# A change to a kernel

A Trainium2 kernel in raw Bass. Each change is traced through the code before it is run; then its result is given, and at the end why.

## The inputs

From the reference program:

~~~python
D_MODEL = 1024
BATCH = 1
SEQ = 256
DEPTH = 1
GRID_W = 64
CTX_LEN = 256
MIX_W = D_MODEL
F_GROUPS = 4
F_DIM = D_MODEL // 8
FOURIER_W = F_GROUPS * F_DIM
GDN_HEADS = 4
GDN_DK = D_MODEL // 8
GDN_DV = D_MODEL // 8
QK_W = GDN_HEADS * GDN_DK
V_W = GDN_HEADS * GDN_DV
IN_W = FOURIER_W + 2 * QK_W + 2 * V_W + 4 * GDN_HEADS
SHORT_CONV = 3
CHUNK = 64
D_FF = ((8 * D_MODEL // 3 + 127) // 128) * 128
EPS = 1e-6
DEPTH_2 = 2
N_MIXERS = 2
N_LAYERS_A = (DEPTH_2 + 1) // 2
N_LAYERS_B = DEPTH_2 // 2
PLE_DIM = 256
CONV_A_WIDTH = 3
D_RNN = D_MODEL
LRU_BLOCK = 256
N_LRU_BLOCKS = D_RNN // LRU_BLOCK
CONV_B_WIDTH = 4
RG_C = 8.0
N_GROUPS = 4
EXPERTS_PER_GROUP = 8
N_EXPERTS = N_GROUPS * EXPERTS_PER_GROUP
TOP_K = 2
D_EXPERT = 512
ROUTE_BLOCK = 128
_drawn_inputs = setup_inputs
def setup_inputs(seed=0):
    out = dict(first_inputs(seed))
    for name, value in second_inputs(seed + 1).items():
        if name != "x":
            out[name + "_2"] = value
    return out
def setup_inputs(seed=0):
    import zlib
    import numpy as np
    out = dict(_drawn_inputs(seed))
    spreads = {}
    factors = {'b_rgate_b_2': 59.177,
     'b_igate_b_2': 31.412,
     'b_router_group_2': 5.198,
     'b_router_expert_2': 4.119,
     'norm_ple_2': 3.757,
     'b_ple_gate_2': 31.043}
    for name, (base, spread) in spreads.items():
        noise = np.random.default_rng([zlib.crc32(name.encode()), seed]).standard_normal(out[name].shape)
        drawn = base * np.exp(spread * noise) if base else spread * noise
        out[name] = __import__('jax').numpy.asarray(drawn.astype(out[name].dtype))
    for name, factor in factors.items():
        out[name] = (out[name] * factor).astype(out[name].dtype)
    return out
~~~

## The kernel

This version passes the check below. Parts that the changes do not touch are left out, as marked.

~~~python
import math
import numpy as np
import concourse.bass as bass
from concourse import mybir
F32 = mybir.dt.float32
F32R = mybir.dt.float32r
I32 = mybir.dt.int32
U32 = mybir.dt.uint32
ALU = mybir.AluOpType
ACT = mybir.ActivationFunctionType
AX = mybir.AxisListType.X
P = 128
D = 1024
KT = D // P
# ... lines 15 to 25 left out
E = N_GROUPS * PER_GROUP
DE = 512
SLOTS = 64
PAIRS = E // 2
RING = 6
LOAD_SLOTS = 4
CHUNK = 4096
# ... lines 33 to 37 left out
def layout(items):
    at, out = 0, {}
    for name, n in items:
        out[name] = (at, n)
        at += n
    return out, at
PARAMS, PARAMS_N = layout([
# ... lines 45 to 50 left out
CONSTS, CONSTS_N = layout([
# ... lines 52 to 54 left out
FOURIER, FOURIER_N = layout([("cos_c", P), ("nsin_c", P), ("w_f", 4 * P), ("cos_l", 2 * SEQ), ("sin_l", 2 * SEQ)])
DENSE = [("ada0", 4, CHUNK), ("w_in", 5, CHUNK), ("fourier", 1, FOURIER_N), ("ada1", 4, CHUNK), ("ada2", 4, CHUNK), ("w_out", 2, CHUNK), ("w_up", 11, CHUNK),
         ("w_down", 8, FT * P), ("w_in_a", 6, CHUNK), ("w_out_a", 2, CHUNK), ("moe0", 0, 0), ("ple0", 2, CHUNK),
         ("ple_w0", 1, 2 * D), ("w_in_b", 4, CHUNK), ("gates", 2, CHUNK), ("w_out_b", 2, CHUNK), ("moe1", 0, 0),
         ("ple1", 2, CHUNK), ("ple_w1", 1, 2 * D)]
SPLIT = ("w_in", "w_out", "w_up", "w_down", "w_in_a", "w_out_a", "ple0", "w_in_b", "w_out_b", "ple1")
USES = [("ada0", 8), ("kv", 8), ("q", 2), ("z", 2), ("u", 2), ("dft_w", 2), ("vtok", 4), ("ktok", 4), ("dft_b", 4),
        ("ada1", 8), ("dft_y", 2), ("ada2", 8),
        ("w_out", 4), ("up", FT), ("down", 4), ("in_a", 12), ("out_a", 4), ("ple0", 8), ("in_b", 8), ("gates", 16),
        ("out_b", 4), ("ple1", 8)]
def plan():
    first, n, use, at = {}, 0, {}, 0
    for name, count, _ in DENSE:
        first[name] = n
        n += 6 * PAIRS if name.startswith("moe") else count
    for name, count in USES:
        use[name] = at
        at += count
    free = {}
    for stage in ("ada0", "ada1", "ada2"):
        for c in range(4):
            free[first[stage] + c] = ("dense_full", use[stage] + max(1, 2 * c))
    for c, last in enumerate((4, 8, 10, 12, 14)):
        free[first["w_in"] + c] = ("dense_full", use["kv"] + last)
    free[first["fourier"]] = ("dense_full", use["dft_y"] + 2)
    for stage, users, per, n_chunks in (("w_out", "w_out", 2, 2), ("w_up", "up", 2, 11), ("w_in_a", "in_a", 2, 6),
                                        ("w_out_a", "out_a", 2, 2), ("w_in_b", "in_b", 2, 4), ("w_out_b", "out_b", 2, 2)):
        for c in range(n_chunks):
            free[first[stage] + c] = ("dense_full", use[users] + per * (c + 1))
    for c in range(4):
        free[first["w_down"] + 2 * c] = ("down_half", c + 1)
        free[first["w_down"] + 2 * c + 1] = ("dense_full", use["down"] + c + 1)
    for c in range(2):
        free[first["gates"] + c] = ("dense_full", use["gates"] + 16)
    for layer in range(2):
# ... lines 90 to 98 stand in the diff
                  (first["w_up"], 1): ("vn_mm", 8), (first["w_up"] + 1, 2): ("o_mm", 4),
                  (first["w_out"] + 1, LOAD_SLOTS): ("vn_mm", 8)}
    for name, count, _ in DENSE:
        moe = name.startswith("moe")
        for c in range(6 if moe else count):
            n = first[name] + c
            if moe:
                r = c
            elif name == "fourier":
                r = RING - 1
            elif name in ("ada1", "ada2"):
                r = (c + (1 if name == "ada1" else 2)) % (LOAD_SLOTS - 1)
            elif name == "w_out":
                r, turn = (LOAD_SLOTS - 1, 0)[c], 1
# ... lines 113 to 121 stand in the diff
                high_slot[n], high_after[n] = r, held_until.get((n, r), until.get(r))
                until[r] = free[n]
                splits.append(n)
    by_dve = [(first[name] + c, half) for name, chunks in (
        ("w_in", (3, 4)), ("w_out", (1,)), ("w_up", (1,)), ("w_in_a", range(1, 6)), ("w_out_a", range(2)), ("ple0", (1,)),
        ("w_in_b", range(4)), ("w_out_b", range(2)), ("ple1", (1,))) for c in chunks for half in range(2)]
    by_dve += [(first["w_down"] + c, 0) for c in range(2, 8)] + [(first["w_in_a"], 0)]
    low_done, made = {}, {"w_low": 0, "w_low_dve": 0}
    for n in splits:
        for half in range(2):
            name = "w_low_dve" if (n, half) in by_dve else "w_low"
            made[name] += 1
            low_done[n, half] = (name, made[name])
    return first, use, free, slot, arrival, load_after, splits, high_slot, high_after, low_done
FIRST, USE, FREE, SLOT, ARRIVAL, LOAD_AFTER, SPLITS, HIGH_SLOT, HIGH_AFTER, LOW_DONE = plan()
WORK, WORK_N = layout([
    ("kc", 2048), ("vc", 2048), ("qc", 1024), ("ktok", 2048), ("vtok", 2048), ("zs", 1024), ("cat", 2048),
    ("S", 1024), ("oT", 1024), ("masks", 1152), ("dtmp", 4096), ("small", 328),
])
EGK_ORDER = (2, 3, 4, 6, 5, 7)
SEMAPHORES = [
# ... lines 143 to 153 left out
    "onehot", "onehot_w", "gather_mm", "xg_act", "xg_dve", "gate_mm", "up_mm", "sg_sb", "hh_sb", "t_mm", "ht_sb",
    "down_mm", "y_high", "y_low", "pwt_mm", "chosen", "slot_w", "scat_mm", "scat_add", "moe_done",
    "lru_log", "lru_exp", "lru_var", "lru_sqrt", "lru_h", "fin_ready",
    "down_half", "w_high", "w_low", "w_low_dve", "x_high", "prod_ready", "y_ready", "cat_gated", "lru_mul", "lru_high",
] + [f"slot_full{r}" for r in range(RING)] + ["odd_full0", "odd_full1"] + [f"dense_free{b}" for b in range(BANKS)] \
  + [f"ov_{what}{layer}" for layer in range(2) for what in ("full", "gu", "sg", "hh", "t", "ht", "down", "add")]
def build(nc, t):
    S = {name: nc.alloc_semaphore(name) for name in SEMAPHORES}
    rounded = {}
    def both_ways(name, shape):
        tensor = nc.alloc_sbuf_tensor(name, shape, F32)
        at = nc.sbuf_base - 4 * int(np.prod(shape[1:]))
        rounded[tensor.name] = nc.alloc_sbuf_tensor_at(f"{name}_rounded", shape, F32R, offset=at)
# ... lines 167 to 169 left out
    ring = [both_ways(f"ring{r}", [P, CHUNK]) for r in range(RING)]
    bank = [nc.alloc_psum_tensor(f"bank{b}", [P, 512], F32) for b in range(8)]
# ... lines 172 to 180 left out
    def par(name, a=0, size=None):
        at, n = PARAMS[name]
        return params[:, at + a:at + (n if size is None else a + size)]
    def con(name):
        at, n = CONSTS[name]
        return consts[:, at:at + n]
    def wk(name, size=None, off=0):
        at, n = WORK[name]
        return work[:, at + off:at + off + (size or n)]
    def flat(at, n):
        assert at + n <= WORK_N
        return work[:, at:at + n]
# ... lines 193 to 209 left out
    tmat = grouped(ring[LOAD_SLOTS][:])
    blocks, solved, half_u, half_v = (ring[LOAD_SLOTS - 1][:, 1024 * i:1024 * i + 1024] for i in range(4))
    half_u, half_v = grouped(half_u), grouped(half_v)
    side = wk("oT").rearrange("p (u h t) -> p u h t", u=4, h=HEADS)
    p5, p6 = grouped(ring[1][:, 3072:4096]), grouped(ring[2][:, 0:2048])
    vnew = ring[2][:, 2048:3072].rearrange("p (d h t) -> p d h t", d=2, h=HEADS)
    kd, wt = (ring[i][:, 0:3072].rearrange("p (e h t) -> p e h t", e=6, h=HEADS) for i in range(2))
# ... lines 217 to 237 left out
    fo_b = ring[RING - 1][:, FOURIER_N:FOURIER_N + 2048].rearrange("p (x u g e) -> p x u g e", x=2, u=2, g=4)
# ... lines 239 to 269 left out
    def rt(at, n):
        return flat(6728 + at, NH * n).rearrange("p (u c) -> p u c", u=NH)
# ... lines 272 to 284 left out
    odd = [flat(8192 + CHUNK * x, CHUNK) for x in range(2)]
    pT = flat(16384, 1024).rearrange("p (l k t) -> p l k t", l=2, k=2)
    def arrived(eng, n):
        eng.wait_ge(S[f"slot_full{SLOT[n]}"], ARRIVAL[n])
        return ring[SLOT[n]]
    def parts_of(n):
        size = FT * P if FIRST["w_down"] <= n < FIRST["w_down"] + 8 else CHUNK
        return (0, size // 2), (size // 2, size)
    def released(eng, n):
        eng.wait_ge(S[f"dense_free{n % BANKS}"], n // BANKS + 1)
    ctx_block = nc.Block()
    block = ctx_block.__enter__()
    @block.sync
    def _(sp):
        def load(n, src, size):
            if LOAD_AFTER[n]:
                sem, value = LOAD_AFTER[n]
                sp.wait_ge(S[sem], value)
            sp.dma_start(ring[SLOT[n]][:, 0:size], src).then_inc(S[f"slot_full{SLOT[n]}"], 16)
        sp.dma_start(ctxT, t["ctx"]).then_inc(S["ctx_load"], 16)
        sp.dma_start(hT[:], t["x"]).then_inc(S["x_load"], 16)
        seen = 0
        for name, count, size in DENSE:
            base = FIRST[name]
            if not name.startswith("moe"):
                for c in range(count):
                    load(base + c, t["dense"][seen + c][:, 0:size], size)
                seen += count
# ... lines 313 to 343 stand in the diff
            sp.wait_ge(S["route_ready"], layer + 1)
            over = sp.value_load(flag[0:1, 0:1], min_val=0, max_val=1)
            with sp.If(over > 0):
                gate, up = (t[w][layer].rearrange("e (j p) f -> e p j f", p=P) for w in ("w_gate", "w_up"))
                down = t["w_down"][layer].rearrange("e (j p) f -> e p j f", p=P)
                with sp.Fori(0, E) as e:
                    sp.wait_ge(S[f"ov_down{layer}"], e * 2 + 1)
                    for c, (w, k) in enumerate(((gate, KT), (up, KT), (down, 4))):
                        sp.dma_start(ring[c][:].rearrange("p (j f) -> p j f", j=k), w[e]).then_inc(S[f"ov_full{layer}"], 16)
                sp.wait_ge(S[f"ov_down{layer}"], 2 * E + 1)
                sp.nop()
        sp.wait_ge(S["fin_ready"], 1)
        sp.dma_start(t["out"], yT).then_inc(S["out_store"], 16)
        sp.wait_ge(S["out_store"], 16)
    @block.tensor
    def _(pe):
        mm = nc.tensor.matmul
        count = {}
        def signal(ins, name):
            ins.then_inc(S[name], 1)
            count[name] = count.get(name, 0) + 1
            return count[name]
        def dense(n, tiles):
            if n >= BANKS:
                released(pe, n - BANKS)
            for a, b, products in tiles:
                for k, (w, x) in enumerate(products):
                    last = mm(bank[n % BANKS][:, a:b], w, x, start=k == 0, stop=k == len(products) - 1)
            assert signal(last, "dense_full") == n + 1
        def split_product(out, chunk, tile, x, k, n_k=KT, width=512):
            at = k * width + tile * P
            for j, (r, part) in enumerate(((HIGH_SLOT[chunk], 0), (HIGH_SLOT[chunk], 1), (SLOT[chunk], 0))):
                last = mm(out, rv(ring[r][:, at:at + P]), rv(x[part][k]), start=k == 0 and j == 0,
                          stop=k == n_k - 1 and j == 2)
            return last
        def split_arrived(chunk, k, n_k=KT):
            if k in (0, n_k // 2):
                name, value = LOW_DONE[chunk, 0 if k == 0 else 1]
                pe.wait_ge(S[name], value)
        def dense_split(use, tiles, x, ready=None, n_k=KT, width=512):
# ... lines 384 to 386 left out
            for i, (chunk, tile) in enumerate(tiles):
# ... lines 388 to 417 left out
        def projection(stage, chunk, uses, x, ready, summed=False):
            def tiles(b):
                return USE[stage] + b, [(FIRST[chunk] + b // 2, (2 * b + i) % 4) for i in range(2)]
# ... lines 421 to 425 left out
        def sum_squares(tiles=range(KT)):
            for k in tiles:
                if k % 2 == 0:
                    pe.wait_ge(S["sq_ready"], 4 * (count.get("norms", 0) + 1) + k // 2 + 1)
                last = mm(bank[4][:, 0:SEQ], ones, sq1[:, k], start=k == 0, stop=k == KT - 1)
            if tiles[-1] == KT - 1:
                signal(last, "ss_ready")
                count["norms"] = count.get("norms", 0) + 1
# ... lines 434 to 440 left out
        def ada_rows(part, m):
            n = USE[f"ada{part}"] + max(0, 2 * m - 1)
            w = arrived(pe, FIRST[f"ada{part}"] + m)
# ... lines 444 to 465 left out
        def ab_product(k):
            for j, (w, x) in enumerate(((0, 0), (0, 1), (1, 0))):
# ... lines 468 to 471 left out
        first_uses([(USE["kv"] + i, [(FIRST["w_in"], i)]) for i in range(2)], both, ("xn_ready", 1), ab_product)
        for i in range(2, 8):
            dense_split(USE["kv"] + i, [(FIRST["w_in"] + i // 4, i % 4)], both)
# ... lines 475 to 484 left out
        def four(stage, c):
            for b in range(2):
                dense_split(USE[stage] + b, [(FIRST["w_in"] + c, 2 * b + i) for i in range(2)], x_lat)
                if stage != "q":
                    for a in {("z", 0): (0, 1), ("z", 1): (2, 3), ("u", 0): (4, 5)}.get((stage, b), ()):
# ... lines 490 to 493 left out
        w_fourier = arrived(pe, FIRST["fourier"])
        def fo(name, a=0, n=None):
            at, size = FOURIER[name]
            return w_fourier[:, at + a:at + a + (n or size)]
        def token_major(stage, x):
            for u in range(4):
                s, half = u // 2, u % 2
                n = USE[stage] + u
                released(pe, n - BANKS)
                for h in range(HEADS):
                    last = nc.tensor.transpose(bank[n % BANKS][:, P * h:P * h + P], x[:, h, s, P * half:P * half + P], ident)
                assert signal(last, "dense_full") == n + 1
        for x, name in enumerate(("cos_c", "nsin_c")):
# ... lines 507 to 516 left out
        for i, m in enumerate((cums[0], cums[1], ones)):
# ... lines 518 to 574 left out
        def of_half(s, d=None):
            return [(i, u, h) for i in ((0, 1) if d is None else (d,)) for u in (2 * s, 2 * s + 1) for h in range(HEADS)]
        pe.wait_ge(S["solved"], 2)
        pe.wait_ge(S["att_ready"], 4)
        for s in range(2):
            for pair in range(2):
                first, second = slice(64 * pair, 64 * pair + 32), slice(64 * pair + 32, 64 * pair + 64)
                for i, (d, u, h) in enumerate(of_half(s)):
                    last = mm(bank[4 + 2 * s + pair][second, 32 * i:32 * i + 32], amat[first, d, u, h, second],
# ... lines 584 to 587 left out
        for s in range(2):
            for pair in range(2):
                pe.wait_ge(S[("p5_act", "p5_dve")[pair]], s + 1)
                first, second = slice(64 * pair, 64 * pair + 32), slice(64 * pair + 32, 64 * pair + 64)
                for i, (d, u, h) in enumerate(of_half(s)):
                    out = bank[2 * s + pair][:, 32 * i:32 * i + 32]
                    if pair == 1 or d == 0:
                        last = mm(out[first], p5[second, d, u, h], half_u[second, d, u, h], start=True, stop=True)
                    if pair == 0 or d == 1:
                        last = mm(out[second], half_u[second, d, u, h], p5[second, d, u, h], start=True, stop=True)
                signal(last, "p5x_mm")
        first, second = slice(0, 64), slice(64, 128)
        pe.wait_ge(S["diag_act"], 1)
        pe.wait_ge(S["diag_pool"], 1)
        for s in range(2):
            pe.wait_ge(S["p5x_act"], s + 1)
            pe.wait_ge(S["p5x_dve"], s + 1)
            for d in range(2):
                for i, (_, u, h) in enumerate(of_half(s, d)):
# ... lines 607 to 610 left out
        for s in range(2):
            for d in range(2):
                pe.wait_ge(S[("p6_act", "p6_dve")[d]], s + 1)
                for i, (_, u, h) in enumerate(of_half(s, d)):
# ... lines 615 to 686 left out
        projection("up", "w_up", FT, xparts, ready)
        for b in range(4):
            if b == 3:
                sum_squares(early)
            dense_split(USE["down"] + b, [(FIRST["w_down"] + 2 * b + i, 0) for i in range(2)],
# ... lines 692 to 696 left out
        def moe(layer):
# ... lines 698 to 703 left out
            for b in range(BANKS):
                released(pe, moe.last_use[layer] - b)
# ... lines 706 to 723 left out
            signal(mm(bank[5][:, 2 * E:3 * E], ones, m1, start=False, stop=True), "rank_mm")
            done, extra = layer * PAIRS, layer * (PAIRS + 1)
            def gather(i):
                pe.wait_ge(S["onehot"], i + extra + 1)
                for k in range(KT):
                    out = bank[2 + k // 4][:, P * (k % 4):P * (k % 4) + P]
                    for u in range(NH):
                        slots = rv(oneh[:, u].rearrange("p x s -> p (x s)"))
                        mm(out, rv(xtok_high[:, u, k]), slots, start=u == 0, stop=False)
                        last = mm(out, rv(xtok_low[:, u, k]), slots, start=False, stop=u == NH - 1)
                last.then_inc(S["gather_mm"], 1)
            def scatter(i):
                pe.wait_ge(S["y_low"], i + done + layer)
                pe.wait_ge(S["chosen"], i + done + layer)
                for q in range(4):
                    if q in (0, 3):
                        pe.wait_ge(S["scat_add"], (i - 1) * 4 + (1 if q == 3 else 0) + layer * (4 * PAIRS + 5) + 1)
                    b = bank[(5, 2, 3, 5)[q]]
                    for x in range(2):
                        at = P * (2 * q + x) % 512
                        rest = y_low[q // 2][:, at // SEQ, at % SEQ:at % SEQ + P]
# ... lines 745 to 772 stand in the diff
                pe.wait_ge(S["hh_sb"], i + 1 + done)
                for j in range(4):
                    last = nc.tensor.transpose(bank[4][:, P * j:P * j + P], hh[:, j:DE:4], ident)
                last.then_inc(S["t_mm"], 1)
                pe.wait_ge(S["xg_act"], i + extra + 2)
                pe.wait_ge(S["xg_dve"], i + extra + 2)
                scatter(i + 1)
                pe.wait_ge(S["ht_sb"], i + 1 + done)
                pe.wait_ge(S["onehot_w"], i + 1 + done)
# ... lines 782 to 794 stand in the diff
                experts(h, 1)
            scatter(PAIRS + 1)
            over = pe.value_load(flag[0:1, 0:1], min_val=0, max_val=1)
            with pe.If(over > 0):
                with pe.Fori(0, E) as e:
                    pe.wait_ge(S[f"ov_full{layer}"], e * 48 + 48)
                    for u in range(NH):
                        pe.wait_ge(S[f"ov_add{layer}"], e * 2 + u + 1)
                        for b in range(2):
                            for k in range(KT):
                                last = mm(bank[b][:], xnT[:, k, P * u:P * u + P], ring[b][:, 512 * k:512 * k + 512],
                                          start=k == 0, stop=k == KT - 1)
                        last.then_inc(S[f"ov_gu{layer}"], 1)
                        pe.wait_ge(S[f"ov_hh{layer}"], e * 2 + u + 1)
                        for j in range(4):
                            last = nc.tensor.transpose(bank[4][:, P * j:P * j + P], hh[:, P * j:P * j + P], ident)
                        last.then_inc(S[f"ov_t{layer}"], 1)
                        pe.wait_ge(S[f"ov_ht{layer}"], e * 2 + u + 1)
                        for f in range(KT):
                            out = bank[6 + f // 4][:, P * (f % 4):P * (f % 4) + P]
                            for j in range(4):
                                last = mm(out, ring[2][:, D * j + P * f:D * j + P * f + P], hidT[:, j],
# ... lines 817 to 821 left out
        def ple(layer):
            ready = norm_input()
            for b in range(4):
                chunk = FIRST[f"ple{layer}"] + b // 2
                dense_split(USE[f"ple{layer}"] + 2 * b, [(chunk, (2 * b + i) % 4) for i in range(2)], xparts,
                            None if b else ready)
                w = arrived(pe, FIRST[f"ple_w{layer}"])
# ... lines 829 to 832 left out
        moe.last_use = [USE["out_a"] + 3, USE["out_b"] + 3]
        moe(0)
# ... lines 835 to 839 left out
        wr, wi = (arrived(pe, FIRST["gates"] + x) for x in range(2))
        for d in range(2):
            for j in range(KT):
                at = [((d * 4 + j // 2) * 2 + k) * 256 + P * (j % 2) for k in range(2)]
                dense(USE["gates"] + KT * d + j, [
                    (SEQ * x, SEQ * x + SEQ, [(w[:, at[k]:at[k] + P], uu[:, 2 * (j // 2) + k]) for k in range(2)])
                    for x, w in enumerate((wr, wi))])
        projection("out_b", "w_out_b", 4, [[rr[d][:, k] for k in range(KT)] for d in (1, 0)], ("lru_h", 1), True)
        moe(1)
# ... lines 849 to 855 left out
    def _(act):
        count = {}
        def signal(ins, name):
            ins.then_inc(S[name], 1)
            count[name] = count.get(name, 0) + 1
# ... lines 861 to 863 left out
        def free(ins, use):
# ... lines 865 to 867 left out
        def root(source, out, scale, sem, name):
            act.wait_ge(S[sem], count.get(sem + "s", 0) + 1)
            count[sem + "s"] = count.get(sem + "s", 0) + 1
            after(act.activation(out, source, ACT.Ln, bias=con("eps"), scale=scale))
            signal(act.activation(out, out, ACT.Exp, scale=-0.5), name)
        def squares(src, waits):
            functions(LN_EXP)
            for i, (sem, value) in enumerate(waits):
                act.wait_ge(S[sem], value)
                signal(act.activation(sq1[:, 2 * i:2 * i + 2], src[:, 2 * i:2 * i + 2], ACT.Square), "sq_ready")
            root(bank[4][:, 0:SEQ], bank[5][:, 0:SEQ], 1.0 / D, "ss_ready", "rstd_ready")
        def split_next():
            n = SPLITS[count.get("splits", 0)]
            count["splits"] = count.get("splits", 0) + 1
            w = arrived(act, n)
            if HIGH_AFTER[n]:
                sem, value = HIGH_AFTER[n]
                act.wait_ge(S[sem], value)
            for a, b in parts_of(n):
                signal(act.activation(rv(ring[HIGH_SLOT[n]][:, a:b]), w[:, a:b], ACT.Copy), "w_high")
        def high(out, x):
            signal(act.activation(rv(out), x, ACT.Copy), "x_high")
        def scaled_input(at=None):
            first = count.get("scaled", KT)
            count["scaled"] = first + KT
            for k in range(KT + 1):
                if k < KT:
                    act.wait_ge(S["xn_scaled"], first + k + 1)
                    if at is None:
                        high(xh[:, k], xnT[:, k])
                        continue
                    signal(act.activation(xnT[:, k], xnT[:, k], ACT.Identity, bias=mod[:, at + k, 0:1]), "act_step")
                if k and at is not None:
# ... lines 901 to 905 left out
        def functions(name):
            if held.get("set") != name:
# ... lines 908 to 920 left out
        for i in range(4):
            pair = slice(2 * i, 2 * i + 2)
            act.activation(sq2[:, pair, 0], ctxT[:, pair], ACT.Square)
            signal(act.activation(sq2[:, pair, 1], hT[:, pair], ACT.Square), "sq_ready")
# ... lines 925 to 956 left out
        def to_sbuf(stage, b, out):
            full(USE[stage] + b)
            free(act.activation(out, bank[(USE[stage] + b) % BANKS][:], ACT.Copy), USE[stage] + b)
# ... lines 960 to 989 left out
        def ada_rows(part):
            for m in range(4):
# ... lines 992 to 995 left out
                free(act.activation(ada_row[:, m % 2], bank[n % BANKS][:], ACT.Copy), n)
# ... lines 997 to 1056 left out
        def rows(stage):
            functions(LN_EXP)
            for b in range(4):
                n = USE[stage] + b
                if stage == "down":
# ... lines 1062 to 1064 left out
                free(act.activation(yT[:, 2 * b:2 * b + 2], bank[n % BANKS][:], ACT.Copy), n)
                if b % 2 or stage == "down":
# ... lines 1067 to 1074 left out
        for f in range(FT):
            if f % 2:
                full(USE["up"] + f)
# ... lines 1078 to 1080 left out
            if f:
                released(act, USE["up"] + f - 1)
                high(prodh[:, f - 1], prod[:, f - 1])
        released(act, USE["up"] + FT - 1)
        high(prodh[:, FT - 1], prod[:, FT - 1])
        rows("down")
# ... lines 1087 to 1104 left out
        def moe(layer):
            squares(hT, uses_free(USE[("out_a", "out_b")[layer]]))
            act.wait_ge(S["lg_mm"], layer + 1)
            signal(act.activation(lgT[0:36, :], bank[7][0:36, 0:SEQ], ACT.Copy), "lg_sb")
            def tokens(m):
                act.wait_ge(S["tok_mm"], 4 * layer + m + 1)
                x = bank[m][:].rearrange("p (f k) -> p k f", k=KT)
                part = (slice(None), m // 2, slice(None), slice(64 * (m % 2), 64 * (m % 2) + 64))
                act.activation(xtok_low[part], x, ACT.Copy)
                signal(act.activation(rv(xtok_high[part]), x, ACT.Copy), "tok_sb")
            tokens(0)
            act.wait_ge(S["route_dve"], 2 * layer + 1)
            for u in range(NH):
                last = act.activation(rt(52, 4)[:, u], lg[:, u, 0:4], ACT.Exp, bias=rt(50, 1)[:, u], accum_out=rt(60, 1)[:, u])
            signal(last, "route_act")
            tokens(1)
            act.wait_ge(S["route_dve"], 2 * layer + 2)
            signal(act.activation(rt(190, 1), rt(188, 1), ACT.Exp), "route_act")
            tokens(2)
            tokens(3)
            done, extra = layer * PAIRS, layer * (PAIRS + 1)
            functions(SILU)
# ... lines 1127 to 1133 stand in the diff
                act.wait_ge(S["t_mm"], i + done + 1)
                act.activation(hidT, bank[4][:], ACT.Copy).then_inc(S["ht_sb"], 1)
                act.wait_ge(S["pwt_mm"], i + extra + 2)
                act.activation(weighed, bank[4][:, 0:SEQ], ACT.Identity, accum_out=slot_w).then_inc(S["slot_w"], 1)
                act.wait_ge(S["slot_w"], i + done + layer + 2)
                for half in range(2):
                    act.wait_ge(S["down_mm"], i * 2 + 2 * done + half + 1)
                    act.activation(rv(y_high[half]), bank[6 + half][:], ACT.Identity, scale=slot_w).then_inc(S["y_high"], 1)
            over = act.value_load(flag[0:1, 0:1], min_val=0, max_val=1)
            with act.If(over > 0):
                with act.Fori(0, E) as e:
                    for u in range(NH):
                        act.wait_ge(S[f"ov_gu{layer}"], e * 2 + u + 1)
                        act.activation(sg, bank[0][:], ACT.Silu).then_inc(S[f"ov_sg{layer}"], 1)
                        act.wait_ge(S[f"ov_t{layer}"], e * 2 + u + 1)
                        act.activation(hidT, bank[4][:], ACT.Copy).then_inc(S[f"ov_ht{layer}"], 1)
        def ple(layer):
            held.clear()
            functions(LN_EXP)
            split_next()
            squares(hT, [("moe_done", layer + 1)] * 4)
# ... lines 1155 to 1157 left out
            for b in range(4):
# ... lines 1159 to 1164 left out
                free(last, n)
                if layer == 0 and b == 1:
                    split_next()
        moe(0)
# ... lines 1169 to 1177 left out
        for b in range(4):
            n = USE["in_b"] + 4 + b
            full(n)
            free(act.activation(yg[:, 2 * b:2 * b + 2], bank[n % BANKS][:], ACT.Gelu_apprx_tanh), n)
# ... lines 1182 to 1184 left out
        for i in range(2 * KT + 1):
            if i < 2 * KT:
# ... lines 1187 to 1190 left out
                free(act.activation(gi[d][:, j], bank[n % BANKS][:, SEQ:512], ACT.Sigmoid, bias=par("b_ig", 8 * d + j, 1)), n)
# ... lines 1192 to 1212 left out
        moe(1)
# ... lines 1214 to 1216 left out
    def _(pool):
        pool.memset(wk("S", KT * 32), 0.0).then_inc(S["zeroed"], 1)
        n_split = [0]
        def split_low(chunks):
            for _ in range(chunks):
                n = SPLITS[n_split[0]]
                for i, (a, b) in enumerate(parts_of(n)):
# ... lines 1224 to 1226 left out
                    w = ring[SLOT[n]][:, a:b]
                    pool.tensor_tensor(rv(w), w, rv(ring[HIGH_SLOT[n]][:, a:b]), ALU.subtract).then_inc(S["w_low"], 1)
# ... lines 1229 to 1232 left out
        pool.memset(ring[LOAD_SLOTS][:], 0.0).then_inc(S["tt_zero"], 1)
# ... lines 1234 to 1280 left out
        for layer in range(2):
            done, extra = layer * PAIRS, layer * (PAIRS + 1)
# ... lines 1283 to 1287 left out
            with pool.Fori(0, PAIRS) as i:
# ... lines 1289 to 1299 left out
    def _(dve):
        v = nc.vector
        count = {}
        def signal(ins, name):
            ins.then_inc(S[name], 1)
            count[name] = count.get(name, 0) + 1
# ... lines 1306 to 1308 left out
        def free(ins, use):
# ... lines 1310 to 1314 left out
        def low(x, high, name):
            count["highs"] = count.get("highs", 0) + 1
            dve.wait_ge(S["x_high"], count["highs"])
            signal(v.tensor_tensor(rv(x), x, rv(high), ALU.subtract), name)
        def weights_low(n, halves=(0, 1)):
            for half in halves:
                a, b = parts_of(n)[half]
                dve.wait_ge(S["w_high"], 2 * SPLITS.index(n) + half + 1)
                w = ring[SLOT[n]][:, a:b]
                count["w_low_dve"] = count.get("w_low_dve", 0) + 1
                assert LOW_DONE[n, half] == ("w_low_dve", count["w_low_dve"])
                v.tensor_tensor(rv(w), w, rv(ring[HIGH_SLOT[n]][:, a:b]), ALU.subtract).then_inc(S["w_low_dve"], 1)
        def roots():
            count["roots"] = count.get("roots", 0) + 1
# ... lines 1329 to 1356 left out
        def ada_step(part, m):
            first = USE[f"ada{part}"]
            if m < 4:
# ... lines 1360 to 1363 left out
                free(v.tensor_copy(ada_row[:, m % 2], x[:]), n)
            if m:
                n = first + min(2 * m, 7)
                x = full(n)[:].rearrange("p (i c) -> p i c", i=4)[:, :, 0:2]
                at = 4 * (4 * part + m - 1)
                free(v.tensor_tensor(mod[:, at:at + 4], x, bc(par("b_ada", at, 4), [P, 4, 2]), ALU.add), n)
# ... lines 1370 to 1374 left out
        for i, (tile, m, g) in enumerate(((8, 1, "g_pre_mix"), (8, 0, "g_pre_mix"))):
# ... lines 1376 to 1381 left out
        for k in range(KT + 2):
# ... lines 1383 to 1386 left out
            for s, src in enumerate((ctxT, hT)):
                ins = v.scalar_tensor_tensor(xn[:, k, s], src[:, k], gains[:, s, k:k + 1], bank[5][:, SEQ * s:SEQ * s + SEQ],
                                             ALU.mult, ALU.mult)
            signal(ins, "xn_scaled")
        def conv3(n, out, x, w):
# ... lines 1392 to 1394 left out
            ins = v.scalar_tensor_tensor(out[..., a], x[..., b], w(2), out[..., a], ALU.mult, ALU.add)
# ... lines 1396 to 1398 left out
        for i in range(8):
            n = USE["kv"] + i
            b = full(n)
            free(conv3(n, (kc if i < 4 else vc)[:, i % 4], b[:].rearrange("p (s t) -> p s t", s=2), conv_w(4 + i)), n)
# ... lines 1403 to 1408 left out
        for b in range(2):
# ... lines 1410 to 1413 left out
            free(ins, n)
            weights_low(FIRST["w_in"] + 3, (b,))
# ... lines 1416 to 1428 left out
        weights_low(FIRST["w_in"] + 4)
# ... lines 1430 to 1483 left out
        def ada_columns(part, m):
            n = USE[f"ada{part}"] + min(2 * m, 7)
            x = full(n)[:].rearrange("p (i c) -> p i c", i=4)[:, :, 0:2]
            at = 4 * (4 * part + m - 1)
            free(v.tensor_tensor(mod[:, at:at + 4], x, bc(par("b_ada", at, 4), [P, 4, 2]), ALU.add), n)
# ... lines 1489 to 1555 left out
        weights_low(FIRST["w_out"] + 1)
        residual(lambda k: gains[:, 3, k:k + 1])
        scaled(hT, lambda k: gains[:, 2, k:k + 1])
        weights_low(FIRST["w_up"] + 1)
        def gated(f):
            n = USE["up"] + f
            dve.wait_ge(S["ffn_silu"], f + 1)
            free(v.tensor_tensor(prod[:, f], bank[n % BANKS][:, 0:SEQ], sgate[:, f % 2], ALU.mult), n)
        for f in range(FT):
            x = full(USE["up"] + f)[:, SEQ:2 * SEQ].rearrange("p (r c) -> p r c", r=ROWS)
# ... lines 1566 to 1568 left out
            for dy, dx in taps:
                r0, r1, c0, c1 = max(0, -dy), ROWS - max(0, dy), max(0, -dx), GRID_W - max(0, dx)
                dst = o[:, r0:r1, c0:c1]
                ins = v.scalar_tensor_tensor(dst, x[:, r0 + dy:r1 + dy, c0 + dx:c1 + dx],
# ... lines 1573 to 1584 left out
        for c in range(2, 8):
            weights_low(FIRST["w_down"] + c, (0,))
        weights_low(FIRST["w_in_a"], (0,))
# ... lines 1588 to 1594 left out
        weights_low(FIRST["w_in_a"] + 1)
        for j in range(KT):
# ... lines 1597 to 1599 left out
            ins = v.tensor_tensor(ch[:, j % 2], c_sb[:, j % 2], x[:, SEQ:2 * SEQ], ALU.mult)
            free(ins, n)
            released(dve, n)
            after(conv3(None, cu[:, j % 4], ch[:, j % 2], lambda i: par("conv_a", 3 * j + i, 1)))
            if j % 2:
                n = USE["in_a"] + 3 * (j // 2) + 2
                x = full(n)
                for i in range(2):
                    m = j - 1 + i
                    ins = v.tensor_tensor(yT[:, m], x[:, SEQ * i:SEQ * i + SEQ], cu[:, m % 4], ALU.mult)
                free(ins, n)
                if j > 1:
                    low_pair(j - 3)
            if j in (1, 2, 3, 5):
                weights_low(FIRST["w_in_a"] + (1, 2, 3, 5).index(j) + 2)
            elif j == 6:
                weights_low(FIRST["w_out_a"])
        low_pair(6)
        weights_low(FIRST["w_out_a"] + 1)
        def add_output(stage):
            for b in range(4):
                n = USE[stage] + b
                x = full(n)
                pair = slice(2 * b, 2 * b + 2)
                free(v.tensor_tensor(hT[:, pair], hT[:, pair], x[:].rearrange("p (k t) -> p k t", k=2), ALU.add), n)
        add_output("out_a")
        def moe(layer):
            done, extra = layer * PAIRS, layer * (PAIRS + 1)
            scaled(hT, lambda k: par("norm_ffn", 8 * layer + k, 1), False)
            for half in range(2):
                v.memset(rv(y_high[half]).bitcast(F32), 0.0)
                last = v.memset(rv(y_low[half]).bitcast(F32), 0.0)
# ... lines 1632 to 1673 left out
            for i, m in enumerate((m1, m2)):
# ... lines 1675 to 1695 left out
            signal(v.memset(rt(602, 1), 0.0), "pwt_mm")
            def select(pair):
                for u in range(NH):
                    last = v.tensor_tensor(rv(oneh[:, u]), iota.unsqueeze(1).to_broadcast([P, 2, SLOTS]),
                                           bc(rankm[:, u, bass.ds(pair * 2, 2)], [P, 2, SLOTS]), ALU.is_equal)
                last.then_inc(S["onehot"], 1)
            def take():
                v.tensor_copy(xg[:, 4:8], bank[3][:].rearrange("p (k s) -> p k s", k=4)).then_inc(S["xg_dve"], 1)
            def add(i):
                base = layer * (4 * PAIRS + 5) + 1
                dve.wait_ge(S["scat_add"], i * 4 + base)
                for q in range(4):
                    dve.wait_ge(S["scat_mm"], i * 4 + layer * (4 * PAIRS + 4) + q + 1)
                    pair = slice(2 * q, 2 * q + 2)
                    v.tensor_tensor(hT[:, pair], hT[:, pair], bank[(5, 2, 3, 5)[q]][:].rearrange("p (k t) -> p k t", k=2), ALU.add)\
                        .then_inc(S["scat_add"], 1)
            select(0)
            dve.wait_ge(S["gather_mm"], extra + 1)
            take()
            with dve.Fori(0, PAIRS) as i:
                dve.wait_ge(S["gather_mm"], i + extra + 1)
# ... lines 1717 to 1723 stand in the diff
                add(i)
                dve.wait_ge(S["slot_w"], i + done + layer + 2)
                v.tensor_scalar(rv(chosen), weighed, 0.0, None, ALU.is_gt).then_inc(S["chosen"], 1)
                for half in range(2):
                    dve.wait_ge(S["y_high"], i * 2 + 2 * done + half + 1)
                    ins = v.scalar_tensor_tensor(rv(y_low[half]), bank[6 + half][:].rearrange("p (k t) -> p k t", k=2), slot_w,
                                                 rv(y_high[half]).rearrange("p (k t) -> p k t", k=2), ALU.mult, ALU.subtract)
                ins.then_inc(S["y_low"], 1)
            add(PAIRS)
            dve.wait_ge(S["scat_add"], (layer + 1) * (4 * PAIRS + 5))
            over = dve.value_load(flag[0:1, 0:1], min_val=0, max_val=1)
            with dve.If(over > 0):
                v.memset(rt(604, 1), 0.0).then_inc(S[f"ov_down{layer}"], 1)
                v.memset(rt(606, 1), 0.0).then_inc(S[f"ov_add{layer}"], 1)
                with dve.Fori(0, E) as e:
                    for u in range(NH):
                        dve.wait_ge(S[f"ov_sg{layer}"], e * 2 + u + 1)
                        v.scalar_tensor_tensor(hh, sg, wov[:, u, bass.ds(e, 1)], bank[1][:], ALU.mult, ALU.mult)\
                            .then_inc(S[f"ov_hh{layer}"], 1)
                        dve.wait_ge(S[f"ov_down{layer}"], e * 2 + u + 2)
                        dve.wait_ge(S[f"ov_add{layer}"], e * 2 + u + 1)
# ... lines 1745 to 1751 left out
        def ple(layer):
            scaled(hT, lambda k: par("norm_ple", 8 * layer + k, 1))
            weights_low(FIRST[f"ple{layer}"] + 1)
            for b in range(4):
# ... lines 1756 to 1758 left out
                pair = slice(2 * b, 2 * b + 2)
                g = gsb[:, pair]
                free(v.tensor_tensor(g, g, x[:].rearrange("p (k t) -> p k t", k=2), ALU.mult), n + 1)
                released(dve, n + 1)
                signal(v.tensor_tensor(hT[:, pair], hT[:, pair], g, ALU.add), "h_ready")
                if layer == 0 and b == 1:
                    weights_low(FIRST["w_in_b"])
        moe(0)
# ... lines 1767 to 1770 left out
        weights_low(FIRST["w_in_b"] + 1)
# ... lines 1772 to 1776 left out
        for b in range(4):
# ... lines 1778 to 1786 left out
            free(last, n)
            if b % 2:
                weights_low(FIRST["w_in_b"] + 2 + b // 2)
        weights_low(FIRST["w_out_b"])
        for d in range(2):
            for j in range(KT):
# ... lines 1793 to 1795 left out
                if d == 0 and j == KT // 2:
                    weights_low(FIRST["w_out_b"] + 1)
# ... lines 1798 to 1810 left out
        back = slice(None, None, -1)
        for i in range(KT + 2):
            before = count["dve_step"]
            if i < KT:
                signal(v.tensor_tensor_scan(gi[1][:, i, back], rr[1][:, i, back], th[1][:, i, back], 0.0, ALU.mult, ALU.add),
# ... lines 1816 to 1822 left out
        moe(1)
# ... lines 1824 to 1853 left out
_ORDER = ["x", "ctx", "p", "params", "consts", "masks", "dense", "w_gate", "w_up", "w_down"]
def kernel(**inputs):
# ... lines 1856 to 1880 left out
    def chunks(w, width=512):
# ... lines 1882 to 1887 left out
    ada = chunks(a["w_ada"][0])
    dense = ada[:4]
    dense += [c for n in (1024, 1536, 512, 2048, 0) for c in chunks(w_in[:, n:n + 512])]
    dense += [np.concatenate([dft[n] for n in FOURIER], 1)] + ada[4:]
    dense += chunks(a["w_out"][0]) + chunks(tile_order(a["w_up"][0], up_order)) + chunks(a["w_down"][0], P)
    dense += chunks(tile_order(a["w_in_a_2"][0], a_order)) + chunks(a["w_out_a_2"][0])
    dense += chunks(a["w_ple_gate_2"][0]) + chunks(a["w_ple_2"][0], D)
    dense += chunks(a["w_in_b_2"][0][:, D:]) + chunks(a["w_in_b_2"][0][:, :D]) + gate_w + chunks(a["w_out_b_2"][0])
    dense += chunks(a["w_ple_gate_2"][1]) + chunks(a["w_ple_2"][1], D)
    stream = np.zeros((len(dense), P, CHUNK), np.float32)
    for i, c in enumerate(dense):
        stream[i, :, :c.shape[1]] = c
    arrays = {
# ... lines 1901 to 1903 left out
        "w_gate": a["w_exp_gate_2"], "w_up": a["w_exp_up_2"], "w_down": a["w_exp_down_2"],
# ... lines 1905 to 1912 left out
~~~

## The check

Each version is built for the chip and then run in the instruction-level simulator with its race detector on. The run must end, and the outputs must be finite and agree with the reference within bounds. A version can fail by a data race, a semaphore race, a deadlock, NaN or inf, wrong values, a read of memory that it has not written, or a refusal by the build. The simulator fills memory that was never written with NaN and refuses most reads of bytes that still belong to an earlier tile.

## Change 1, to the kernel above

~~~diff
--- before.py
+++ after.py
@@ -90,9 +90,9 @@
         free[first[f"ple{layer}"]] = ("dense_full", use[f"ple{layer}"] + 3)
         free[first[f"ple{layer}"] + 1] = ("dense_full", use[f"ple{layer}"] + 7)
         free[first[f"ple_w{layer}"]] = ("dense_full", use[f"ple{layer}"] + 8)
-        for c, (sem, per) in enumerate((("gate_mm", 1), ("gate_mm", 1), ("up_mm", 1), ("up_mm", 1), ("down_mm", 2), ("down_mm", 2))):
+        for c, sem in enumerate(("gate_mm", "gate_mm", "up_mm", "up_mm", "down_mm", "down_mm")):
             for i in range(PAIRS):
-                free[first[f"moe{layer}"] + 6 * i + c] = (sem, per * (layer * PAIRS + i + 1))
+                free[first[f"moe{layer}"] + 6 * i + c] = (sem, 2 * (layer * PAIRS + i + 1))
     slot, arrival, load_after, splits, high_slot, high_after = {}, {}, {}, [], {}, {}
     loads, until, turn = [0] * RING, {}, 0
     held_until = {(first["w_out"], 3): ("vn_mm", 1), (first["w_out"] + 1, 0): ("ds_mm", 6),
@@ -113,9 +113,9 @@
             else:
                 r, turn = turn % LOAD_SLOTS, turn + 1
             until[r] = held_until.get((n, r), until.get(r))
-            slot[n], arrival[n], load_after[n] = r, 16 * (loads[r] + 1), until.get(r)
+            slot[n], arrival[n], load_after[n] = r, 16 * (loads[r] + (2 if moe else 1)), until.get(r)
             own = moe and c < 2
-            loads[r] += (PAIRS // 2 if own else PAIRS) if moe else 1
+            loads[r] += (PAIRS if own else 2 * PAIRS) if moe else 1
             until[r] = free[n + 6 * (PAIRS - (2 if own else 1))] if moe else free[n]
             if name in SPLIT:
                 r = LOAD_SLOTS + len(splits) % 2
@@ -313,31 +313,45 @@
                 continue
             layer = int(name[3:])
             gate, up = (t[w][layer].rearrange("e (p j) f -> e p (j f)", j=KT) for w in ("w_gate", "w_up"))
-            down = t["w_down"][layer].rearrange("e (p j) f -> e p (j f)", j=4)
-            chunks = (gate, gate, up, up, down, down)
-            def used(c, pair, back):
-                sem, value = FREE[base + c]
-                sp.wait_ge(S[sem], value + (pair - back) * (2 if c >= 4 else 1))
+            down = t["w_down"][layer].rearrange("e (p j) f -> e p j f", j=4)
+            def half_of(w, half):
+                if w is down:
+                    return lambda e: w[e][:, :, 512 * half:512 * half + 512]
+                return lambda e: w[e][:, 2048 * half:2048 * half + 2048]
+            def place(x, w, half):
+                if w is down:
+                    return x.rearrange("p (j f) -> p j f", j=4)[:, :, 512 * half:512 * half + 512]
+                return x[:, 2048 * half:2048 * half + 2048]
+            def load_pair(w, pair, into, name, at, freed=None):
+                for half in range(2):
+                    if freed:
+                        sp.wait_ge(S[freed[0]], freed[1] + half)
+                    for c in range(2):
+                        sp.dma_start(place(into[c], w, half), half_of(w, half)(pair * 2 + c)).then_inc(S[f"{name}{at + half}"], 16)
+            done = layer * PAIRS
+            whole = [ring[c][:] for c in range(6)]
             def load_gates(pair, into, name):
-                for c in range(2):
-                    sp.dma_start(into[c], gate[pair * 2 + c]).then_inc(S[f"{name}{c}"], 16)
+                load_pair(gate, pair, into, name, 0, ("gate_mm", pair * 2 + 2 * (done - 2) + 1))
             def load_rest(pair):
-                for c in range(2, 6):
-                    used(c, pair, 1)
-                    sp.dma_start(ring[c][:], chunks[c][pair * 2 + c % 2]).then_inc(S[f"slot_full{c}"], 16)
+                load_pair(up, pair, whole[2:4], "slot_full", 2, ("up_mm", pair * 2 + 2 * (done - 1) + 1))
+                load_pair(down, pair, whole[4:6], "slot_full", 4, ("down_mm", pair * 2 + 2 * (done - 1) + 1))
+            def load_first(c):
+                sem, value = LOAD_AFTER[base + c]
+                sp.wait_ge(S[sem], value)
+                w = (gate, up, down)[c // 2]
+                for half in range(2):
+                    sp.dma_start(place(whole[c], w, half), half_of(w, half)(c % 2)).then_inc(S[f"slot_full{c - c % 2 + half}"], 16)
             order = sorted(range(6), key=lambda c: LOAD_AFTER[base + c][1])
             early = [c for c in order if layer and LOAD_AFTER[base + c][1] <= USE["out_b"]]
             for c in early:
-                load(base + c, chunks[c][c % 2], CHUNK)
+                load_first(c)
             sp.wait_ge(*((S["h_ready"], 2 * KT), (S["lru_h"], KT))[layer])
-            load_gates(1, odd, "odd_full")
+            load_pair(gate, 1, odd, "odd_full", 0)
             for c in order[len(early):]:
-                load(base + c, chunks[c][c % 2], CHUNK)
+                load_first(c)
             with sp.Fori(1, PAIRS // 2) as h:
-                used(0, h * 2, 2)
-                load_gates(h * 2, [ring[0][:], ring[1][:]], "slot_full")
+                load_gates(h * 2, whole[0:2], "slot_full")
                 load_rest(h * 2 - 1)
-                used(0, h * 2 + 1, 2)
                 load_gates(h * 2 + 1, odd, "odd_full")
                 load_rest(h * 2)
             load_rest(PAIRS - 1)
@@ -745,28 +759,32 @@
                         mm(b[:, SEQ * x:SEQ * x + SEQ], rv(y_high[q // 2][:, at:at + P]), rv(chosen), start=True, stop=False)
                         last = mm(b[:, SEQ * x:SEQ * x + SEQ], rv(rest), rv(chosen), start=False, stop=True)
                     last.then_inc(S["scat_mm"], 1)
-            def arrived_gate(h, x, c):
+            def gates_arrived(h, x, half):
                 if x:
-                    pe.wait_ge(S[f"odd_full{c}"], h * 16 + 16 * (layer * PAIRS // 2 + 1))
-                    return odd[c]
-                pe.wait_ge(S[f"slot_full{c}"], h * 16 + ARRIVAL[FIRST[f"moe{layer}"] + c])
-                return ring[c]
-            def arrived_pair(i, c):
-                pe.wait_ge(S[f"slot_full{c}"], i * 16 + ARRIVAL[FIRST[f"moe{layer}"] + c])
-                return ring[c]
+                    pe.wait_ge(S[f"odd_full{half}"], h * 32 + 32 * (layer * PAIRS // 2 + 1))
+                else:
+                    pe.wait_ge(S[f"slot_full{half}"], h * 32 + ARRIVAL[FIRST[f"moe{layer}"] + half])
+            def pair_arrived(i, c):
+                pe.wait_ge(S[f"slot_full{c}"], i * 32 + ARRIVAL[FIRST[f"moe{layer}"] + c])
             pe.wait_ge(S["tok_low"], 4 * (layer + 1))
             gather(0)
             def experts(h, x):
                 i = h * 2 + x
                 pe.wait_ge(S["xg_act"], i + extra + 1)
                 pe.wait_ge(S["xg_dve"], i + extra + 1)
-                for b, sem in ((bank[0], "gate_mm"), (bank[1], "up_mm")):
-                    ws = [arrived_gate(h, x, y) if sem == "gate_mm" else arrived_pair(i, 2 + y) for y in range(2)]
+                for b, sem, ws in ((bank[0], "gate_mm", odd if x else ring[0:2]), (bank[1], "up_mm", ring[2:4])):
                     for k in range(KT):
+                        if k % (KT // 2) == 0:
+                            half = 2 * k // KT
+                            if sem == "gate_mm":
+                                gates_arrived(h, x, half)
+                            else:
+                                pair_arrived(i, 2 + half)
                         for y in range(2):
                             last = mm(b[64 * y:64 * y + 64, :], xg[:, k, 64 * y:64 * y + 64],
                                       ws[y][:, 512 * k:512 * k + 512], start=k == 0, stop=k == KT - 1)
-                    last.then_inc(S[sem], 1)
+                        if (k + 1) % (KT // 2) == 0:
+                            last.then_inc(S[sem], 1)
                 pe.wait_ge(S["scat_add"], i * 4 + layer * (4 * PAIRS + 5) + 1)
                 gather(i + 1)
                 pe.wait_ge(S["chosen"], i + 1 + done + layer)
@@ -782,13 +800,13 @@
                 for u in range(NH):
                     last = nc.tensor.transpose(bank[4][:, P * u:P * u + P], onehw[:, u].rearrange("p x s -> p (x s)"), ident)
                 last.then_inc(S["pwt_mm"], 1)
-                ws = [arrived_pair(i, 4 + y) for y in range(2)]
                 for half in range(2):
+                    pair_arrived(i, 4 + half)
                     for j in range(4):
                         for y in range(2):
                             at = D * j + 512 * half
                             last = mm(bank[6 + half][64 * y:64 * y + 64, :], hidT[:, j, 64 * y:64 * y + 64],
-                                      ws[y][:, at:at + 512], start=j == 0, stop=j == 3)
+                                      ring[4 + y][:, at:at + 512], start=j == 0, stop=j == 3)
                     last.then_inc(S["down_mm"], 1)
             with pe.Fori(0, PAIRS // 2) as h:
                 experts(h, 0)
@@ -1127,7 +1145,7 @@
             act.wait_ge(S["gather_mm"], extra + 1)
             act.activation(xg[:, 0:4], bank[2][:], ACT.Copy).then_inc(S["xg_act"], 1)
             with act.Fori(0, PAIRS) as i:
-                act.wait_ge(S["gate_mm"], i + done + 1)
+                act.wait_ge(S["gate_mm"], i * 2 + 2 * done + 2)
                 act.activation(sg, bank[0][:], ACT.Silu).then_inc(S["sg_sb"], 1)
                 act.wait_ge(S["gather_mm"], i + extra + 2)
                 act.activation(xg[:, 0:4], bank[2][:], ACT.Copy).then_inc(S["xg_act"], 1)
@@ -1717,7 +1735,7 @@
                 dve.wait_ge(S["onehot_w"], i + done + 1)
                 select(i + 1)
                 dve.wait_ge(S["sg_sb"], i + done + 1)
-                dve.wait_ge(S["up_mm"], i + done + 1)
+                dve.wait_ge(S["up_mm"], i * 2 + 2 * done + 2)
                 v.tensor_tensor(hh, sg, bank[1][:], ALU.mult).then_inc(S["hh_sb"], 1)
                 dve.wait_ge(S["gather_mm"], i + extra + 2)
                 take()
~~~

### Trace

1. Hunks in order.
 - `free` for the moe chunks: `gate_mm` and `up_mm` now count 2 per pair, like `down_mm`.
 - `arrival` and `loads`: 32 per pair on `slot_full0..5`.
 - SP: every expert load outside the overflow branch becomes two half loads. Both experts' half 0 goes to one semaphore and half 1 to the next. Buffers are ring 0 to 5 and `odd`.
 - PE gate/up: waits per half and an increment per half. PE down: a wait per half.
 - ACT and DVE: waits on `gate_mm` and `up_mm` are doubled.

2. Do the halves match the reads? Gate and up: PE at k=0..3 reads columns 0 to 2047, and k=4..7 reads 2048 to 4095. `place` gives exactly `2048 * half` onward. Down: PE reads `D * j + 512 * half`, and `place` writes `[:, :, 512*half:...]` for all four j. The bytes agree, and both tensors are F32 on a plain copy.

3. Do the counts agree inside the loop? For slot 0, first pair: c=0 and c=1 each add 16, and ARRIVAL is 16*(loads+2), so the PE wait at h=0 is base+32. At h=1 it is base+64, and at h=7 base+256. `loads` grows by PAIRS=16, which is 16*16=256. Slots 2 to 5 grow by 32 loads, 512, for 16 pairs. For `odd`, layer 1 starts at 32*(8+1)=288, after 8 odd pairs of 32. All agree.

4. Are refills ordered? h=1, even pair 2: the wait is 4+2*(0-2)+1=1 for half 0 and 2 for half 1, so pair 0's half is finished. Pair 3: 3 and 4, after pair 1. `load_rest(1)`: `up_mm` 1 then 2, after pair 0. The last, `load_rest(15)`: 29 and 30, after pair 14. Layer 1 adds 32. Each increment follows PE's own wait on the matching full count, and the Trainium skill says matmuls complete in program order. Within the loop, two DMAs share a semaphore but only the full 32 is waited for, so partial counts from either cannot release PE early.

5. Consumers: ACT waits `i*2 + 2*done + 2`, both halves of bank 0; at i=15 that is 32. DVE does the same for bank 1. The group opens at k=0 and stops at k=7, unchanged. Leaving the moe, ring 0 is free at `gate_mm` 30, after both halves of pair 14; pair 15 reads `odd`. This closes.

6. Now the crossing of semaphores. `load_first(c)` waits only for ring c, yet increments `slot_full{c - c % 2 + half}`, two semaphores. Earlier, each dense load on a slot was ordered after the slot's last use. Can a moe load increment a neighbour's semaphore while somebody may still wait there for a dense chunk?

7. Slots before moe0, from `turn`: w_up starts at turn 1, ends at 12. w_down takes 0,1,2,3,0,1,2,3. w_in_a takes 0,1,2,3,0,1. w_out_a takes 2,3. So LOAD_AFTER for moe0 is c=0: in_a+10; c=1: in_a+12; c=2: out_a+2; c=3: out_a+4; c=4: out_a+2; c=5: out_a+4 (splits 32 and 33 hold slots 4 and 5). The order is 0,1,2,4,3,5.

8. Layer 1: ple0 0,1; ple_w0 2; w_in_b 3,0,1,2; gates 3,0; w_out_b 1,2. `early` is c=0 and c=3, both after gates+16. c=0 half 1 adds to `slot_full1`, where w_out_b chunk 0 was loaded. DVE performs `weights_low(FIRST["w_out_b"])` before its gates loop, and that waits `w_high`, which follows ACT's `arrived`. PE's last gates uses need banks of earlier gates uses, which ACT drains. c=3 half 0 adds to `slot_full2`, holding w_out_b chunk 1. Its `weights_low` stands at d=0, j=4, and use 16 is far later. The bank releases appear to carry the order, though DVE's gate lines are partly left out.

9. Layer 0, c=0: SP waits dense_full in_a+10, then half 1 adds 16 to `slot_full1`. Ring 1's last dense chunk is w_in_a chunk 5, whose load needs only in_a+4 (chunk 1 finished). ACT's `split_next` waits `slot_full1 >= ARRIVAL` of chunk 5. Is that wait before in_a+10? In_a+10 means uses 0 to 9, chunks 0 to 4. Use 9 needs the low half of chunk 4, made by DVE at j=3, and banks of earlier uses. With four rotating banks, use 5 is freed at j=3 too. DVE's `weights_low` of chunk 5 stands at j=5, after those. Nothing PE needs for use 9 includes chunk 5.

10. Could another wait order it? SP next loads w_out_a (in_a+6, in_a+8), with no wait on chunk 5's completion. `h_ready` at 2*KT appears to concern the residuals before in_a; its signals are left out. ACT's chunk 5 high part goes to slot 5, after in_a+8, so ACT gets there around the same time. ACT's in_a lines are left out, so its exact place is unknown; only a split of chunk 5 placed unusually early would close this.

11. What follows: chunk 5's DMA and the gate half can be in flight together, both adding to `slot_full1`. ACT's wait at the chunk 5 count may be met by a mixture. The Trainium skill's DMA page says completion is not FIFO per issuing engine and that two DMAs in flight sharing one semaphore can pass a wait early. In time chunk 5 has a long head start, so values would likely be right; the order is nevertheless missing.

12. The same shape for c=2: after out_a+2, half 1 adds to `slot_full3`, where w_out_a chunk 1 lies, used only by out_a uses 2 and 3. DVE's `weights_low(FIRST["w_out_a"] + 1)` comes after `low_pair(6)`, and use 1 needs only chunk 0 and the x parts. Again no printed line orders ACT's wait on chunk 1 before.

13. Slots 4 and 5: slot 4 has no dense loads, and `slot_full5` only the fourier one, waited for by PE long before. Clean.

14. Weighing: byte ranges, counts and refills are sound. The exposed place is the entry into moe0, where the `slot_full1` and `slot_full3` increments are not ordered with ACT's waits for the last dense chunks. The forecast is a semaphore race, with some doubt from ACT's omitted lines.

Verdict before the run: it fails with a semaphore race (chance of passing: 40 in 100).

### Result

The version failed with a semaphore race.

~~~text
SemaphoreRace: SP (I-161) increments semaphore 227:slot_full1 from 192 to 208 and is not ordered after Activation (I-7915)'s wait for it >= 192, which can be met by SP (I-149) (incremented it to 192) and also by this update: on hardware the wait may pass after either.
~~~

## Trying a fix

Steps 9 to 11 found this fault: SP I-161 is the `load_first(0)` half on `slot_full1`, 192 is `w_in_a` chunk 5's arrival (twelve loads of 16), and Activation I-7915 waits for that. A repair must make each first load wait for both rings of its pair.

~~~diff
--- before.py
+++ after.py
@@ -337,16 +337,12 @@
                 load_pair(down, pair, whole[4:6], "slot_full", 4, ("down_mm", pair * 2 + 2 * (done - 1) + 1))
             def load_first(c):
-                sem, value = LOAD_AFTER[base + c]
+                sem, value = max(LOAD_AFTER[base + c], LOAD_AFTER[base + (c ^ 1)])
                 sp.wait_ge(S[sem], value)
                 w = (gate, up, down)[c // 2]
                 for half in range(2):
                     sp.dma_start(place(whole[c], w, half), half_of(w, half)(c % 2)).then_inc(S[f"slot_full{c - c % 2 + half}"], 16)
-            order = sorted(range(6), key=lambda c: LOAD_AFTER[base + c][1])
-            early = [c for c in order if layer and LOAD_AFTER[base + c][1] <= USE["out_b"]]
-            for c in early:
-                load_first(c)
             sp.wait_ge(*((S["h_ready"], 2 * KT), (S["lru_h"], KT))[layer])
             load_pair(gate, 1, odd, "odd_full", 0)
-            for c in order[len(early):]:
+            for c in range(6):
                 load_first(c)
             with sp.Fori(1, PAIRS // 2) as h:
~~~

All six entries count `dense_full`, so `max` picks the later use. The pairs then wait for `in_a`+12, `out_a`+4, `out_a`+4, and in layer 1 for `out_b`+2, +4, +4; each follows the split that waited for the neighbour's chunk. No first load qualifies as early, so that branch goes. Those uses need no expert load, which argues against a deadlock. Counts stay unchanged; a second race in the halved refills remains the main risk. Chance of passing: 86 in 100.

The patched version passed the check.

The run bears out the cause; it was not run on a chip. The patch cures the fault but adds more order than needed. "must make each first load wait for both rings" is too strong: the message faults only the half sent to `slot_full1`, while c=4 now waits for `out_a`+4 though step 13 found its slots clean. In layer 1, c=3 now waits for all four uses of `out_b` and c=0 for the first two. Nor does each wait follow a split of the neighbour's chunk: the `gates` chunks before layer 1 are not split, PE waits for them itself, and no split waits on `slot_full4` or `slot_full5`. That a use waits for its split rests on left-out lines of `dense_split` and `first_uses`.

## Why change 1 failed

An increment that a wait did not count is safe when it is ordered after that wait, or after the increments which the wait counted. One of the two is enough, and `in_a`+10 gave neither: uses 0 to 9 read chunks 0 to 4. Before the change, `load` signalled the semaphore of the ring whose last use it had waited for.

If some of the expert half's increments land before all of chunk 5's, a mixture can bring 176 up to ACT's wait for 192, so a chip could split unfinished weights; that was not run.

The trace in hindsight. Steps 6, 9 and 10 decided it: the guard on one ring need not cover the waits on its neighbour's semaphore. Steps 9 and 10 rested on ACT's left-out `in_a` lines and the unprinted value of `BANKS`; the failing run settles the missing order. Step 10's remark on `in_a`+8 does not place ACT's wait: in `split_next`, `arrived` stands before the wait for `HIGH_AFTER`. Step 12's second case, `slot_full3` from `load_first(2)`, is not named by the message; the patched version holds that load until `out_a`+4. Step 8 rested on left-out gate lines and was not tested by itself: the patched version holds c=0 of layer 1 until `out_b`+2 and c=3 until `out_b`+4.

To carry over. When a load's completion is moved to another buffer's semaphore, check, for every wait on that semaphore that does not count this load, that the load is ordered after the wait or after the increments which the wait counts, especially at the first load after a different phase.
